# A change to a kernel

A Trainium2 kernel in Tile for eight cores. Each change is traced through the code before it is run; then its result is given, and at the end why.

## The inputs

From the reference program:

~~~python
D_MODEL = 1024
BATCH = 1
SEQ = 256
DEPTH = 2
GRID_W = 64
CTX_LEN = 256
ROPE_THETA = 10000.0
NORM_EPS = 1e-6
NEG_INF = -1e30
Q_BLOCK = 128
HEAD_DIM = 64
A_HEADS = 8
A_KV_HEADS = 2
B_HEADS = 8
B_KV_HEADS = 2
WINDOW = 128
A_Q_W = A_HEADS * HEAD_DIM
A_KV_W = A_KV_HEADS * HEAD_DIM
B_Q_W = B_HEADS * HEAD_DIM
B_KV_W = B_KV_HEADS * HEAD_DIM
EVEN_WIDTHS = (A_Q_W, A_KV_W, A_KV_W, B_Q_W, B_KV_W, B_KV_W)
EVEN_IN_W = sum(EVEN_WIDTHS)
EVEN_OUT_W = (A_HEADS + B_HEADS) * HEAD_DIM
C_HEADS = 8
C_Q_LORA = 384
C_KV_LORA = 256
C_NOPE = 128
C_ROPE = 64
C_V = 128
C_IN_W = C_Q_LORA + C_KV_LORA + C_ROPE
PEER_HEADS = 8
PEER_KEYS = 128
PEER_EXPERTS = PEER_KEYS * PEER_KEYS
PEER_KEY_DIM = 256
PEER_TOPK = 16
PEER_BLOCK = 128
N_EVEN = (DEPTH + 1) // 2
N_ODD = DEPTH // 2
kernel_name = "hybrid_gqa_swa_mla_peer_prefix_dit"
~~~

The reference program's inputs, by name, type and shape, before any split over the cores:

~~~text
x: bfloat16 [1, 256, 1024]
c: bfloat16 [1, 1024]
ctx: bfloat16 [1, 256, 1024]
c_ctx: bfloat16 [1024]
mod_w: bfloat16 [2, 1024, 6144]
mod_b: bfloat16 [2, 6144]
mix_norm: bfloat16 [2, 1024]
ffn_norm: bfloat16 [2, 1024]
even_w_in: bfloat16 [1, 1024, 1536]
even_w_out: bfloat16 [1, 1024, 1024]
a_q_norm: bfloat16 [1, 64]
a_k_norm: bfloat16 [1, 64]
b_q_norm: bfloat16 [1, 64]
b_k_norm: bfloat16 [1, 64]
b_sink: bfloat16 [1, 8]
mla_w_in: bfloat16 [1, 1024, 704]
mla_q_a_norm: bfloat16 [1, 384]
mla_kv_a_norm: bfloat16 [1, 256]
mla_w_uq: bfloat16 [1, 384, 1536]
mla_w_ukv: bfloat16 [1, 256, 2048]
mla_q_nope_norm: bfloat16 [1, 128]
mla_q_rope_norm: bfloat16 [1, 64]
mla_k_nope_norm: bfloat16 [1, 128]
mla_k_rope_norm: bfloat16 [1, 64]
mla_w_out: bfloat16 [1, 1024, 1024]
peer_w_query: bfloat16 [2, 1024, 2048]
peer_sub_keys: bfloat16 [2, 8, 2, 128, 128]
peer_u: bfloat16 [2, 16384, 1024]
peer_v: bfloat16 [2, 16384, 1024]
~~~

## The kernel

This version passes the check below. Parts that the changes do not touch are left out, as marked.

~~~python
import numpy as np
import concourse.bass as bass
from concourse import mybir
# ... lines 4 to 9 stand in the diff
F16 = mybir.dt.float16
F32 = mybir.dt.float32
U32 = mybir.dt.uint32
I32 = mybir.dt.int32
ACT = mybir.ActivationFunctionType
ALU = mybir.AluOpType
AX = mybir.AxisListType
PSUM = bass.MemoryType.PSUM
GROUPS = [list(range(8))]
ALL = ("core_a", "core_b", "hbm")
EPS = 1e-6
NEG = -1e30
def input_shard_spec():
    return {
        "mod_w": (None, None, ALL),
# ... lines 25 to 32 left out
def _rope():
    t = np.arange(256)
    row = (t // 64).astype(np.float32)
    col = (t % 64).astype(np.float32)
# ... lines 37 to 40 left out
    S = np.repeat(s, 2, axis=1)
# ... lines 42 to 51 left out
class K:
    pass
def kernel(tc, ins, outs):
    nc = tc.nc
    V, S, P, T, G = nc.vector, nc.scalar, nc.gpsimd, nc.tensor, nc.gpsimd
    sp = nc.sync
    pid = sp.partition_id()
# ... lines 59 to 73 left out
    msk = np.zeros((2, 128, 2, 256), np.float32)
    for qt in range(2):
        q = qt * 128 + np.arange(128)
        k = np.arange(256)
        msk[1, :, qt, :] = np.where(np.abs(k[None] - q[:, None]) <= 128, 0.0, NEG)
    import ml_dtypes
    d_rope = nc.inline_tensor(rope_np.reshape(256, 128), name="c_rope")
    d_ropo = nc.inline_tensor(rope_own.reshape(512, 128), name="c_ropo")
    d_pc = nc.inline_tensor(pc, name="c_pc")
    d_msk = nc.inline_tensor(msk.reshape(256, 512).astype(ml_dtypes.bfloat16), name="c_msk")
    d_idb = nc.inline_tensor(np.eye(128).astype(ml_dtypes.bfloat16), name="c_idb")
    d_idh = nc.inline_tensor(np.eye(128).astype(np.float16), name="c_idh")
# ... lines 86 to 96 stand in the diff
    ):
        def acc(shape, dt=F32):
            return pacc.tile(shape, dt, name="acc")
        def mm(shape, dt=F32):
            return pmm.tile(shape, dt, name="mm")
        def tr(shape, dt=F32):
            return ptr.tile(shape, dt, name="tr")
        fpool = tc.sbuf_pool(name="front", bufs=1, reuse_waits="tile")
        kp = fpool.__enter__()
        idb = cp.tile([128, 128], BF, name="idb")
        idh = cp.tile([128, 128], F16, name="idh")
        idf = cp.tile([128, 128], F32, name="idf")
        iota = cp.tile([128, 128], F16, name="iota")
        pcs = cp.tile([128, 32], F32, name="pcs")
        vecs = cp.tile([49, 128], BF, name="vecs")
        cc = cp.tile([16, 128], BF, name="cc")
        sp.dma_start(out=idb[:], in_=d_idb[:, :])
        sp.dma_start(out=cc[0:8, :], in_=ins["c"][0].rearrange("(k p) -> k p", p=128))
        sp.dma_start(out=cc[8:16, :], in_=ins["c_ctx"][:].rearrange("(k p) -> k p", p=128))
        sp.dma_start(out=vecs[0:16, :], in_=ins["mix_norm"][:, :].rearrange("l (k p) -> (l k) p", p=128))
        sp.dma_start(out=vecs[16:32, :], in_=ins["ffn_norm"][:, :].rearrange("l (k p) -> (l k) p", p=128))
        sp.dma_start(out=vecs[32:44, :], in_=ins["mod_b"][:, :].rearrange("l (k p) -> (l k) p", p=128))
        sp.dma_start(out=vecs[44:47, :], in_=ins["mla_q_a_norm"][:, :].rearrange("l (k p) -> (l k) p", p=128))
        sp.dma_start(out=vecs[47:49, :], in_=ins["mla_kv_a_norm"][:, :].rearrange("l (k p) -> (l k) p", p=128))
        sp.dma_start(out=idf[:], in_=d_idf[:, :])
        sp.dma_start(out=idh[:], in_=d_idh[:, :])
        modw = wp.tile([128, 8, 768], BF, name="modw", tag="tA")
        for hh in range(2):
            S.dma_start(
                out=modw[:, 4 * hh : 4 * hh + 4, :],
                in_=ins["mod_w"][0, 512 * hh : 512 * hh + 512].rearrange("(k p) n -> p k n", p=128),
            )
# ... lines 129 to 135 stand in the diff
        S_off = [(cb + (pid % 4) * 128, 0, 128), (cb + 512 + ((pid % 4) // 2) * 64, 128, 64), (cb + 640 + ((pid % 4) // 2) * 64, 192, 64)]
        for off, dst, n in S_off:
            sp.dma_start(
                out=win[:, :, dst : dst + n],
                in_=w0[:, bass.ds(off, n)].rearrange("(k p) n -> p k n", p=128),
            )
        rope = cp.tile([128, 2, 2, 64], F32, name="rope")
        sp.dma_start(out=rope[:], in_=d_rope[:, :].rearrange("(t p) (c n) -> p t c n", p=128, c=2))
        mask = cp.tile([128, 2, 256], BF, name="mask")
        sp.dma_start(out=mask[:], in_=d_msk[bass.ds((pid // 4) * 128, 128), :].rearrange("p (t k) -> p t k", t=2))
        gab = cp.tile([128, 4, 64], BF, name="gab")
        for n_, nm in enumerate(["a_q_norm", "b_q_norm", "a_k_norm", "b_k_norm"]):
            sp.dma_start(out=gab[:, n_, :], in_=ins[nm][0:1, :].to_broadcast([128, 64]))
        sink8 = cp.tile([128, 8], BF, name="sink8")
        sp.dma_start(out=sink8[:], in_=ins["b_sink"][0:1, :].to_broadcast([128, 8]))
        xo = kp.tile([64, 1024], BF, name="xo")
        sp.dma_start(out=xo[0:32, :], in_=ins["x"][0, bass.ds(pid * 32, 32), :])
        sp.dma_start(out=xo[32:64, :], in_=ins["ctx"][0, bass.ds(pid * 32, 32), :])
        sp.dma_start(out=iota[:], in_=d_iota[:, :])
        eps = cp.tile([128, 1], F32, name="eps")
# ... lines 156 to 167 stand in the diff
        V.tensor_scalar(e1[:], e1[:], 1.0, None, op0=ALU.add)
        V.reciprocal(e1[:], e1[:])
        V.tensor_tensor(e1[:], e1[:], cc[:], op=ALU.mult)
        slp = tr([128, 16])
        T.transpose(slp[:], e1[:], idf[0:16, 0:16])
        sl = cp.tile([128, 2, 2, 8], F16, name="sl")
        slv = slp[:].rearrange("p (s k) -> p s k", s=2)
        V.tensor_copy(sl[:, 0], slv)
        V.tensor_tensor(sl[:, 1], slv, sl[:, 0], op=ALU.subtract)
        vcp = tr([128, 49], BF)
        T.transpose(vcp[:], vecs[:], idb[0:49, 0:49])
        vc = cp.tile([128, 49], F32, name="vc")
        V.tensor_copy(vc[:], vcp[:])
        mixn = lambda l: vc[:, 8 * l : 8 * l + 8]
# ... lines 182 to 213 stand in the diff
        rstd(rs0[:], ss0[:], 1024, "a")
        xT = wp.tile([128, 8, 512], BF, name="xT", tag="tC")
        for k2 in range(4):
            p = tr([128, 2, 512], BF)
            for kk in range(2):
                for t in range(4):
                    k = 2 * k2 + kk
                    T.transpose(p[:, kk, t * 128 : (t + 1) * 128], xs[:, t, k * 128 : (k + 1) * 128], idb[:])
            if k2 % 2:
                V.tensor_copy(xT[:, 2 * k2 : 2 * k2 + 2, :], p[:])
            else:
                S.copy(xT[:, 2 * k2 : 2 * k2 + 2, :], p[:])
        xop = tr([128, 8, 64], BF)
        for k in range(8):
            T.transpose(xop[:, k, :], xo[:, k * 128 : (k + 1) * 128], idb[0:64, 0:64])
# ... lines 229 to 251 left out
        V.tensor_tensor(gg[:], gg[:], gt[:], op=ALU.add)
        Cg = cp.tile([128, 2, 3, 64], F32, name="Cg")
        Sg = cp.tile([128, 2, 3, 64], F32, name="Sg")
        gx = cp.tile([128, 3, 64], F32, name="gx")
# ... lines 256 to 262 left out
        snk = cp.tile([128, 2], F32, name="snk")
        sn16 = cp.tile([128, 2, 8], F32, name="sn16")
        V.tensor_tensor(sn16[:], pcs[:, 2:18].rearrange("p (h j) -> p h j", h=2), sink8[:].unsqueeze(1).to_broadcast([128, 2, 8]), op=ALU.mult)
        V.tensor_reduce(snk[:], sn16[:], axis=AX.X, op=ALU.add)
# ... lines 267 to 272 stand in the diff
            for hl in range(2):
                for k in range(8):
                    T.matmul(p[:], lhsT=hT[:, hl, k, t * 128 : (t + 1) * 128], rhs=win[:, k, :], start=(hl == 0 and k == 0), stop=(hl == 1 and k == 7))
            V.scalar_tensor_tensor(qkv[:, t, :], p[:], rs0[:, t : t + 1], swb[:, t // 2, :], op0=ALU.mult, op1=ALU.add)
        vhl = kp.tile([128, 2, 4, 64], F16, name="vhl")
        V.tensor_copy(vhl[:, 0], qkv[:, :, 192:256])
        V.tensor_tensor(vhl[:, 1], qkv[:, :, 192:256], vhl[:, 0], op=ALU.subtract)
# ... lines 280 to 282 left out
        V.tensor_reduce(ssq[:], sq[:].rearrange("p t (h d) -> p t h d", d=64), axis=AX.X, op=ALU.add)
# ... lines 284 to 293 left out
        V.tensor_tensor(r1[:, 0:2], r1[:, 0:2], r2[:], op=ALU.add)
        qn = kp.tile([128, 4, 2, 2, 64], F32, name="qn")
        V.tensor_tensor(qn[:, :, 0], r1[:, :, 0:2, :], rsq[:, :, 0:2].unsqueeze(3).to_broadcast([128, 4, 2, 64]), op=ALU.mult)
        for d in range(2):
            V.tensor_tensor(qn[:, :, 1, d, :], r1[:, :, 2, :], rsq[:, :, 2:3].to_broadcast([128, 4, 64]), op=ALU.mult)
        qkT = kp.tile([128, 2, 512], F32, name="qkT")
        for w in range(2):
            p = tr([128, 512])
            for t in range(4):
                T.transpose(p[:, t * 128 : (t + 1) * 128], qn[:, t, w].rearrange("p a b -> p (a b)"), idf[:])
            if w:
# ... lines 305 to 310 stand in the diff
            hs = slice(64 * h, 64 * h + 64)
            for qt in range(2):
                p = acc([128, 512])
                T.matmul(p[:], lhsT=qkT[hs, 0, qt * 128 : qt * 128 + 128], rhs=qkT[hs, 1, :], start=True, stop=False, skip_group_check=True)
                T.matmul(p[:, 0:256], lhsT=idb[:], rhs=mask[:, qt, :], start=False, stop=True, skip_group_check=True)
                V.reduce_max(mx[:, h, qt : qt + 1], p[:], axis=AX.X)
                sps[h, qt] = p[:]
            p = mm([128, 2, 256])
# ... lines 319 to 321 left out
            V.reduce_max(mx[:, h, 2:4], p[:], axis=AX.X)
        nm = kp.tile([128, 2, 4], F32, name="nm")
        snb = snk[:].unsqueeze(2).to_broadcast([128, 2, 4])
        V.tensor_tensor(mx[:], mx[:], snb, op=ALU.max)
        V.tensor_scalar(nm[:], mx[:], -1.0, None, op0=ALU.mult)
        es = kp.tile([128, 2, 4], F32, name="es")
# ... lines 328 to 334 stand in the diff
                S.activation(pr[:, h, qt, 0:n], sps[h, qt], ACT.Exp, bias=nm[:, h, qt : qt + 1], accum_out=zz[:, h, qt : qt + 1])
        V.tensor_tensor(zz[:], zz[:], es[:], op=ALU.add)
        V.reciprocal(zz[:], zz[:])
        pT = wp.tile([128, 2, 6, 256], F16, name="pT", tag="tA")
        for h in range(2):
            for qt in range(4):
                n = 512 if qt < 2 else 256
                V.tensor_scalar(pr[:, h, qt, 0:n], pr[:, h, qt, 0:n], zz[:, h, qt : qt + 1], None, op0=ALU.mult)
                nk = n // 128
                p = tr([128, 4, 128], F16)
                for kt in range(nk):
                    T.transpose(p[:, kt, :], pr[:, h, qt, kt * 128 : (kt + 1) * 128], idh[:])
                k0 = 0 if qt < 2 else 4
                dst = pT[:, h, k0 : k0 + nk, (qt % 2) * 128 : (qt % 2) * 128 + 128]
                if qt % 2:
                    V.tensor_copy(dst, p[:, 0:nk, :])
                else:
                    S.copy(dst, p[:, 0:nk, :])
        op = mm([128, 512])
# ... lines 354 to 362 left out
        opv = op[:].rearrange("p (s c t) -> p s c t", s=2, c=8)
        for s in range(2):
            sl_ = slice(32 * s, 32 * s + 32)
            S.copy(osd[:, :, 0, sl_], opv[:, s])
# ... lines 367 to 372 stand in the diff
            for mi in range(4):
                m = 4 * mh + mi
                for r in range(8):
                    T.matmul(p[:, mi, :], lhsT=wout[:, r, m * 128 : (m + 1) * 128], rhs=orc[:, r, :], start=(r == 0), stop=(r == 7))
            V.tensor_reduce(att[:, 4 * mh : 4 * mh + 4, :], p[:].rearrange("p m (h t) -> p m t h", h=2), axis=AX.X, op=ALU.add)
        def gated_add(dst, x, g, y, nt):
            ns = g.shape[2]
            v = lambda a: a.rearrange("p k (s t) -> p k s t", s=ns)
            tmp = st.tile([128, 8, 64], F32, name="gtmp")
            tv = tmp[:, :, 0:nt]
            V.tensor_tensor(v(tv), v(y), g.unsqueeze(3).to_broadcast([128, 8, ns, nt // ns]), op=ALU.mult)
            V.tensor_tensor(dst, x, tv, op=ALU.add)
        def norm_mod(dst, x, a, b, nt, tag):
            ns = a.shape[2]
            v = lambda q: q.rearrange("p k (s t) -> p k s t", s=ns)
            sqt = st.tile([128, 8, 64], F32, name="gtmp")
            sv = sqt[:, :, 0:nt]
            V.tensor_tensor(sv, x, x, op=ALU.mult)
            p = tr([128, 64])
            for k in range(8):
                T.matmul(p[:, 0:nt], lhsT=ones[:], rhs=sv[:, k, :], start=(k == 0), stop=(k == 7))
            rs = st.tile([128, 64], F32, name="rsn")
            rstd(rs[:, 0:nt], p[:, 0:nt], 1024, "n%d" % nt)
            V.tensor_tensor(dst, x, rs[:, 0:nt].unsqueeze(1).to_broadcast([128, 8, nt]), op=ALU.mult)
            V.tensor_tensor(v(dst), v(dst), a.unsqueeze(3).to_broadcast([128, 8, ns, nt // ns]), op=ALU.mult)
# ... lines 398 to 447 stand in the diff
                n = 0
                for hl in range(hls):
                    for k in range(8):
                        T.matmul(ps[:, 0:NT], lhsT=w.wq[:, k, p_ * 128 : (p_ + 1) * 128], rhs=h2r[:, :, hl, k, :], start=(n == 0), stop=(n == 8 * hls - 1))
                        n += 1
                qo = [qT[:, z, p_, 0:NT].rearrange("p (g s q) -> p s g q", s=8, g=ntt) for z in range(2)]
                qi = ps[:, 0:NT].rearrange("p (s g q) -> p s g q", s=8, g=ntt)
                S.copy(qo[0], qi)
                V.tensor_tensor(qo[1], qi, qo[0], op=ALU.subtract)
            sv = []
            for tt in range(ntt):
                if tt % 2 == 0:
                    ps = mm([128, 2, 2, 128])
                for p_ in range(2):
                    for hl in range(2):
                        lt = qT[:, hl, p_, 128 * tt : 128 * tt + 128]
                        T.matmul(ps[:, tt % 2, p_, :], lhsT=lt, rhs=w.kT[:, p_, :], start=(hl == 0), stop=(hl == 1))
# ... lines 465 to 479 stand in the diff
            cand = kp.tile([128, 4, NC_], F32, name="cand")
            code = kp.tile([128, 4, NC_], F32, name="code")
            for dst, src in ((cand, v16), (code, xf)):
                for a0, a1 in ((0, 1), (1, 2), (2, 3), (3, 4), (4, 5), (5, 8), (8, 16)):
                    off, n = crows[a0][1], crows[a0][2]
                    na = a1 - a0
                    V.tensor_tensor(
                        dst[:, 0:ntt, off : off + n * na].rearrange("p t (a b) -> p t a b", a=na),
                        src[:, 0:ntt, 0, a0:a1].unsqueeze(3).to_broadcast([128, ntt, na, n]),
                        src[:, 0:ntt, 1, 0:n].unsqueeze(2).to_broadcast([128, ntt, na, n]),
                        op=ALU.add,
# ... lines 491 to 493 left out
            c2 = kp.tile([128, 4, NC_], F32, name="c2")
            for tt in range(ntt):
                V.max(bv[:, tt, 0:8], cand[:, tt, :])
                V.max_index(bx[:, tt, 0:8], bv[:, tt, 0:8], cand[:, tt, :])
                V.match_replace(c2[:, tt, :], bv[:, tt, 0:8], cand[:, tt, :], -3.0e38)
                V.max(bv[:, tt, 8:16], c2[:, tt, :])
                V.max_index(bx[:, tt, 8:16], bv[:, tt, 8:16], c2[:, tt, :])
            bxf = kp.tile([128, 4, 16], F16, name="bxf")
# ... lines 502 to 511 stand in the diff
            V.tensor_scalar(cj[:, 0, 0:ntt], ci[:, 0:ntt], 7, None, op0=ALU.arith_shift_right)
            V.tensor_scalar(cj[:, 1, 0:ntt], ci[:, 0:ntt], 127, None, op0=ALU.bitwise_and)
            snd = kp.tile([128, 4, 3, 16], F16, name="snd")
            for q in range(2):
                V.tensor_copy(snd[:, 0:ntt, q, :], cj[:, q, 0:ntt])
            be = kp.tile([128, 4, 16], F32, name="be")
            bs = kp.tile([128, 4], F32, name="bs")
            V.tensor_tensor(be[:, 0:ntt], bv[:, 0:ntt], bv[:, 0:ntt, 0:1].to_broadcast([128, ntt, 16]), op=ALU.subtract)
            S.activation(be[:, 0:ntt], be[:, 0:ntt], ACT.Exp)
            V.tensor_reduce(bs[:, 0:ntt], be[:, 0:ntt], axis=AX.X, op=ALU.add)
            V.reciprocal(bs[:, 0:ntt], bs[:, 0:ntt])
            V.tensor_tensor(snd[:, 0:ntt, 2, :], be[:, 0:ntt], bs[:, 0:ntt].unsqueeze(2).to_broadcast([128, ntt, 16]), op=ALU.mult)
            rcv_ = kp.tile([16, 12, 8, 16], F16, name="rcv")
# ... lines 525 to 600 stand in the diff
        for o_, nm_, n_ in ((0, "mla_q_nope_norm", 128), (128, "mla_q_rope_norm", 64), (192, "mla_k_nope_norm", 128), (320, "mla_k_rope_norm", 64)):
            sp.dma_start(out=gm_[:, o_ : o_ + n_], in_=ins[nm_][0:1, :].to_broadcast([128, n_]))
        scl = 192.0**-0.5
        gqs = cp.tile([128, 192], F32, name="gqs")
        V.tensor_scalar(gqs[:], gm_[:, 0:192], scl, None, op0=ALU.mult)
        gks = cp.tile([128, 192], F32, name="gks")
        V.tensor_copy(gks[:], gm_[:, 192:384])
        Cq = cp.tile([128, 2, 64], F32, name="Cq")
        Sq = cp.tile([128, 2, 64], F32, name="Sq")
# ... lines 610 to 612 left out
            V.tensor_tensor(Sq[:, t, 0::2], rope[:, t, 1, 0::2], gpe[:, 1::2], op=ALU.mult)
            V.tensor_tensor(Sq[:, t, 1::2], rope[:, t, 1, 1::2], gpe[:, 0::2], op=ALU.mult)
        Co = cp.tile([64, 2, 64], F32, name="Co")
        gko = gks[0:64, 128:192]
# ... lines 617 to 622 stand in the diff
        V.tensor_copy(h3h[:], h3[:])
        pa = mm([64, 384])
        pb = mm([64, 320])
        for k in range(8):
            T.matmul(pa[:], lhsT=h3h[:, k, :], rhs=mwin[:, k, 0:384], start=(k == 0), stop=(k == 7))
        for k in range(8):
            T.matmul(pb[:], lhsT=h3h[:, k, :], rhs=mwin[:, k, 384:704], start=(k == 0), stop=(k == 7))
        ss3 = kp.tile([64, 3], F32, name="ss3")
        rs3 = kp.tile([64, 3], F32, name="rs3")
        for q, (ap, n) in enumerate(((pa[:], 384), (pb[:, 0:256], 256), (pb[:, 256:320], 64))):
            S.activation(junk[0:64, 0:n], ap, ACT.Square, accum_out=ss3[:, q : q + 1], scale=float(n) ** -0.5)
        rstd(rs3[:], ss3[:], 1, "c")
        cn = kp.tile([64, 704], F16, name="cn")
        S.activation(cn[:, 0:384], pa[:], ACT.Copy, scale=rs3[:, 0:1])
# ... lines 637 to 642 left out
        V.tensor_tensor(cn[:, 640:704], kr[:, 0], kr[:, 1], op=ALU.add)
        csd = kp.tile([128, 288], F16, name="csd")
        V.memset(csd[64:128, 224:288], 0.0)
        ps = tr([128, 288], F16)
        for k in range(3):
            T.transpose(ps[:, 32 * k : 32 * k + 32], cn[0:32, 128 * k : 128 * k + 128], idh[0:32, 0:32])
        for k in range(2):
            T.transpose(ps[:, 96 + 64 * k : 160 + 64 * k], cn[:, 384 + 128 * k : 512 + 128 * k], idh[0:64, 0:64])
        T.transpose(ps[0:64, 224:288], cn[:, 640:704], idh[0:64, 0:64])
# ... lines 652 to 659 stand in the diff
        V.tensor_copy(cka[:].rearrange("p k (r t) -> p r k t", r=8), ca[:, :, 96:224].rearrange("p r (k t) -> p r k t", k=2))
        ssm = kp.tile([128, 8], F32, name="ssm")
        rsm = kp.tile([128, 8], F32, name="rsm")
        qps, kps = [], []
        for qt in range(2):
            p = mm([128, 192])
            for k in range(3):
                T.matmul(p[:], lhsT=cqa[:, k, 128 * qt : 128 * qt + 128], rhs=wuq[:, k, :], start=(k == 0), stop=(k == 2))
            S.activation(junk[:, 0:128], p[:, 0:128], ACT.Square, accum_out=ssm[:, qt : qt + 1], scale=128.0**-0.5)
            S.activation(junk[:, 0:64], p[:, 128:192], ACT.Square, accum_out=ssm[:, 2 + qt : 3 + qt], scale=0.125)
            qps.append(p)
        for kt in range(4):
            p = acc([128, 256])
# ... lines 673 to 695 left out
        ps = tr([128, 2, 256], F16)
# ... lines 697 to 701 left out
        ps = tr([128, 512], F16)
# ... lines 703 to 709 left out
        for qt in range(2):
# ... lines 711 to 714 left out
            S.activation(pr1[:, qt], p[:], ACT.Exp, bias=m8[:, qt : qt + 1], accum_out=z8[:, qt : qt + 1])
            V.reciprocal(z8[:, qt : qt + 1], z8[:, qt : qt + 1])
            V.tensor_scalar(pr1[:, qt], pr1[:, qt], z8[:, qt : qt + 1], None, op0=ALU.mult)
            ps = tr([128, 4, 128], F16)
            for kt in range(4):
                T.transpose(ps[:, kt], pr1[:, qt, 128 * kt : 128 * kt + 128], idh[:])
            if qt:
                V.tensor_copy(pT1[:, :, 128 * qt : 128 * qt + 128], ps[:])
            else:
                S.copy(pT1[:, :, 128 * qt : 128 * qt + 128], ps[:])
        p = mm([128, 256])
        for kt in range(4):
            T.matmul(p[:], lhsT=vt1[:, kt], rhs=pT1[:, kt], start=(kt == 0), stop=(kt == 3))
        os1 = kp.tile([128, 8, 32], F16, name="os1")
# ... lines 729 to 734 stand in the diff
                T.matmul(p[:, m, :], lhsT=mwo[:, r, m * 128 : (m + 1) * 128], rhs=or1[:, r, :], start=(r == 0), stop=(r == 7))
        lat = lambda g: g[:, :, 0:1]
# ... lines 737 to 746 stand in the diff
        for mh in range(2):
            p = mm([32, 512])
# ... lines 749 to 754 stand in the diff
~~~

## The check

Each version is built for the chip and then run in the instruction-level simulator with its race detector on. The run must end, and the outputs must be finite and agree with the reference within bounds. A version can fail by a data race, a semaphore race, a deadlock, NaN or inf, wrong values, a read of memory that it has not written, or a refusal by the build. The simulator fills memory that was never written with NaN and refuses most reads of bytes that still belong to an earlier tile. Tile gives a tile its slot at its first write; tiles of one tag take their slots in the order in which the code first writes them, while other ready work may be reordered; a deadlock over slots is found when the kernel is built.

## Change 1, to the kernel above

~~~diff
--- before.py
+++ after.py
@@ -4,6 +4,7 @@
 from concourse.kernels.custom_comms.mesh import (
     tile_mesh_allgather_device,
     tile_mesh_alltoall_device,
+    tile_mesh_einops_device,
     tile_mesh_reducescatter_device,
 )
 BF = mybir.dt.bfloat16
@@ -86,11 +87,12 @@
     d_idf = nc.inline_tensor(np.eye(128).astype(np.float32), name="c_idf")
     d_iota = nc.inline_tensor(np.tile(np.arange(128), (128, 1)).astype(np.float16), name="c_iota")
     crows, NC_ = _cand()
+    d_io8 = nc.inline_tensor(np.tile(np.repeat(np.arange(128), 8), (128, 1)).astype(np.float16), name="c_io8")
     with (
         tc.sbuf_pool(name="const", bufs=1) as cp,
         tc.sbuf_pool(name="wts", bufs=1) as wp,
         tc.sbuf_pool(name="state", bufs=1) as st,
-        tc.sbuf_pool(name="ust", bufs=2) as up,
+        tc.sbuf_pool(name="ust", bufs=9) as up,
         tc.psum_pool(name="pacc", bufs=4) as pacc,
         tc.psum_pool(name="pmm", bufs=2) as pmm,
         tc.psum_pool(name="ptr", bufs=2) as ptr,
@@ -129,7 +131,7 @@
         xs = wp.tile([128, 4, 1024], BF, name="xs", tag="tD")
         sp.dma_start(out=xs[:, 0:2, :], in_=ins["x"][0].rearrange("(t p) d -> p t d", p=128))
         sp.dma_start(out=xs[:, 2:4, :], in_=ins["ctx"][0].rearrange("(t p) d -> p t d", p=128))
-        sp.dma_start(out=pcs[:], in_=d_pc[bass.ds(pid, 1), :].partition_broadcast(128) if False else d_pc[bass.ds(pid, 1), :].to_broadcast([128, 32]))
+        sp.dma_start(out=pcs[:], in_=d_pc[bass.ds(pid, 1), :].to_broadcast([128, 32]))
         win = kp.tile([128, 8, 256], BF, name="win")
         cb = (pid // 4) * 768
         w0 = ins["even_w_in"][0]
@@ -156,12 +158,18 @@
         V.memset(eps[:], EPS)
         ones = cp.tile([128, 128], F32, name="ones")
         V.memset(ones[:], 1.0)
+        nhalf = cp.tile([128, 64], F32, name="nhalf")
+        V.memset(nhalf[:], -0.5)
         def rstd(dst, ss, n, tag):
             sh = list(ss.shape)
             t = st.tile(sh, F32, name="ln_" + tag)
-            p = sh[0]
-            S.activation(t[:], ss, ACT.Ln, bias=eps[0:p, :], scale=1.0 / n)
-            S.activation(dst, t[:], ACT.Exp, scale=-0.5)
+            V.tensor_scalar(t[:], ss, 1.0 / n, EPS, op0=ALU.mult, op1=ALU.add)
+            e = nhalf[0 : sh[0], :]
+            if len(sh) == 3:
+                e = e[:, 0 : sh[1] * sh[2]].rearrange("p (a b) -> p a b", a=sh[1])
+            else:
+                e = e[:, 0 : sh[1]]
+            G.tensor_tensor(dst, t[:], e, op=ALU.pow)
         e1 = cp.tile([16, 128], F32, name="e1")
         V.tensor_scalar(e1[:], cc[:], -1.0, 80.0, op0=ALU.mult, op1=ALU.min)
         S.activation(e1[:], e1[:], ACT.Exp)
@@ -182,32 +190,72 @@
         ffnn = lambda l: vc[:, 16 + 8 * l : 24 + 8 * l]
         def bc(ap, shape):
             return ap.to_broadcast(shape)
-        def mods(l):
+        def mods_local(l, mw):
             ps = tr([128, 6, 4])
             for b in range(6):
                 for k in range(8):
-                    T.matmul(ps[:, b, :], lhsT=modw[:, k, b * 128 : (b + 1) * 128], rhs=sl[:, :, :, k].rearrange("p a b -> p (a b)"), start=(k == 0), stop=(k == 7))
+                    T.matmul(ps[:, b, :], lhsT=mw[:, k, b * 128 : (b + 1) * 128], rhs=sl[:, :, :, k].rearrange("p a b -> p (a b)"), start=(k == 0), stop=(k == 7))
             ms = cp.tile([128, 6, 2], F32, name="ms%d" % l)
             V.tensor_reduce(ms[:], ps[:].rearrange("p b (h s) -> p b s h", h=2), axis=AX.X, op=ALU.add)
             V.tensor_tensor(ms[:], ms[:], vc[:, 32 + 6 * l : 38 + 6 * l].unsqueeze(2).to_broadcast([128, 6, 2]), op=ALU.add)
-            ma = cp.tile([128, 8, 12], F32, name="ma%d" % l)
-            tile_mesh_allgather_device(tc, ma[:], ms[:].rearrange("p a b -> p (a b)"), "R p f -> S p R f", replica_groups=GROUPS)
-            m = ma[:].rearrange("p r (b s) -> p (r b) s", s=2)
+            return ms
+        def mods_all(l, ma, E):
+            m = ma.rearrange("p r (b s) -> p (r b) s", s=2)
             am = cp.tile([128, 8, 2], F32, name="am%d" % l)
             af = cp.tile([128, 8, 2], F32, name="af%d" % l)
-            V.tensor_scalar(am[:], m[:, 8:16, :], 1.0, None, op0=ALU.add)
-            V.tensor_tensor(am[:], am[:], mixn(l).unsqueeze(2).to_broadcast([128, 8, 2]), op=ALU.mult)
-            V.tensor_scalar(af[:], m[:, 32:40, :], 1.0, None, op0=ALU.add)
-            V.tensor_tensor(af[:], af[:], ffnn(l).unsqueeze(2).to_broadcast([128, 8, 2]), op=ALU.mult)
+            E.tensor_scalar(am[:], m[:, 8:16, :], 1.0, None, op0=ALU.add)
+            E.tensor_tensor(am[:], am[:], mixn(l).unsqueeze(2).to_broadcast([128, 8, 2]), op=ALU.mult)
+            E.tensor_scalar(af[:], m[:, 32:40, :], 1.0, None, op0=ALU.add)
+            E.tensor_tensor(af[:], af[:], ffnn(l).unsqueeze(2).to_broadcast([128, 8, 2]), op=ALU.mult)
             o = K()
             o.am, o.af, o.sm, o.gm, o.sf, o.gf = am[:], af[:], m[:, 0:8, :], m[:, 16:24, :], m[:, 24:32, :], m[:, 40:48, :]
             return o
-        m0 = mods(0)
-        S.dma_start(out=(modw1 := wp.tile([128, 8, 768], BF, name="modw1", tag="tB"))[:], in_=ins["mod_w"][1].rearrange("(k p) n -> p k n", p=128))
-        modw = modw1
-        m1 = mods(1)
+        ms0 = mods_local(0, modw)
+        ma0 = cp.tile([128, 8, 12], F32, name="ma0")
+        tile_mesh_allgather_device(tc, ma0[:], ms0[:].rearrange("p a b -> p (a b)"), "R p f -> S p R f", replica_groups=GROUPS)
+        m0 = mods_all(0, ma0[:], V)
+        def load_u(l, gate):
+            raws = []
+            for i2 in range(8):
+                u = up.tile([128, 2, 1024], BF, name="u")
+                if gate is not None and i2 == 0:
+                    V.tensor_copy(u[0:1, 0, 0:1], gate)
+                sp.dma_start(out=u[:], in_=ins["peer_u"][l, 256 * i2 : 256 * i2 + 256].rearrange("(i j) d -> j i d", j=128))
+                raws.append(u)
+            return raws
+        def trans_u(u, vec):
+            ut = up.tile([128, 2, 8, 128], BF, name="u")
+            for ii in range(2):
+                p = tr([128, 8, 128], BF)
+                for k in range(8):
+                    T.transpose(p[:, k, :], u[:, ii, k * 128 : (k + 1) * 128], idb[:])
+                if vec and ii:
+                    V.tensor_copy(ut[:, ii], p[:])
+                else:
+                    S.copy(ut[:, ii], p[:])
+            return ut
+        def load_v(l, mg):
+            v = wp.tile([128, 16, 512], BF, name="v%d" % mg)
+            for i4 in range(2):
+                sp.dma_start(out=v[:, 8 * i4 : 8 * i4 + 8, :], in_=ins["peer_v"][l, 1024 * i4 : 1024 * i4 + 1024, 512 * mg : 512 * mg + 512].rearrange("(i j) d -> j i d", j=128))
+            return v
+        def load_q(l):
+            wq = wp.tile([128, 8, 256], BF, name="wq")
+            sp.dma_start(out=wq[:], in_=ins["peer_w_query"][l].rearrange("(k p) n -> p k n", p=128))
+            sk = wp.tile([128, 2, 128], BF, name="sk")
+            sp.dma_start(out=sk[:], in_=ins["peer_sub_keys"][l, 0].rearrange("a n k -> n a k"))
+            return wq, sk
+        def trans_q(sk):
+            kT = wp.tile([128, 2, 128], BF, name="kT")
+            p = tr([128, 2, 128], BF)
+            for a in range(2):
+                T.transpose(p[:, a, :], sk[:, a, :], idb[:])
+            V.tensor_copy(kT[:], p[:])
+            return kT
+        raw0 = load_u(0, ma0[0:1, 0, 0:1])
+        uts0 = []
         ss0 = kp.tile([128, 4], F32, name="ss0")
-        junk = cp.tile([128, 1024], BF, name="junk")
+        junk = kp.tile([128, 1024], BF, name="junk")
         for t in range(4):
             S.activation(junk[:], xs[:, t, :], ACT.Square, accum_out=ss0[:, t : t + 1])
         rs0 = kp.tile([128, 4], F32, name="rs0")
@@ -267,6 +315,12 @@
         V.tensor_tensor(snk[:], snk[:], pcs[:, 18:20], op=ALU.add)
         wout = wp.tile([128, 8, 1024], BF, name="wout", tag="tC")
         sp.dma_start(out=wout[:], in_=ins["even_w_out"][0].rearrange("(r p) n -> p r n", p=128))
+        modw1 = wp.tile([128, 8, 768], BF, name="modw1", tag="tD")
+        sp.dma_start(out=modw1[:], in_=ins["mod_w"][1].rearrange("(k p) n -> p k n", p=128))
+        io8 = cp.tile([128, 128, 8], F16, name="io8")
+        sp.dma_start(out=io8[:], in_=d_io8[:, :].rearrange("p (a b) -> p a b", b=8))
+        wq0, sk0 = load_q(0)
+        vv0 = [load_v(0, mg) for mg in range(2)]
         qkv = kp.tile([128, 4, 256], F32, name="qkv")
         for t in range(4):
             p = mm([128, 256])
@@ -305,6 +359,8 @@
                 V.tensor_copy(qkT[:, w, :], p[:])
             else:
                 S.copy(qkT[:, w, :], p[:])
+        for c in range(4):
+            uts0.append(trans_u(raw0[c], False))
         mx = kp.tile([128, 2, 4], F32, name="mx")
         sps = {}
         for h in range(2):
@@ -328,7 +384,7 @@
         V.tensor_tensor(es[:], snb, mx[:], op=ALU.subtract)
         S.activation(es[:], es[:], ACT.Exp)
         zz = kp.tile([128, 2, 4], F32, name="zz")
-        pr = wp.tile([128, 2, 4, 512], F16, name="pr", tag="tB")
+        pr = wp.tile([128, 2, 4, 512], F16, name="pr", tag="tB0")
         for h in range(2):
             for qt in range(4):
                 n = 512 if qt < 2 else 256
@@ -367,6 +423,10 @@
             V.tensor_tensor(osd[:, :, 1, sl_], opv[:, s], osd[:, :, 0, sl_], op=ALU.subtract)
         orc = kp.tile([128, 8, 128], F16, name="orc")
         tile_mesh_alltoall_device(tc, orc[:], osd[:].rearrange("p c h t -> p c (h t)"), replica_groups=GROUPS)
+        ms1 = mods_local(1, modw1)
+        kT0 = trans_q(sk0)
+        for c in range(4, 8):
+            uts0.append(trans_u(raw0[c], True))
         att = st.tile([128, 8, 64], F32, name="att", tag="h2")
         for mh in range(2):
             p = mm([128, 4, 128])
@@ -398,50 +458,31 @@
             V.tensor_tensor(v(dst), v(dst), b.unsqueeze(3).to_broadcast([128, 8, ns, nt // ns]), op=ALU.add)
         x1 = st.tile([128, 8, 64], F32, name="x1")
         gated_add(x1[:], xst[:], m0.gm, att[:], 64)
-        def load_peer(l):
-            o = K()
-            o.wq = wp.tile([128, 8, 256], BF, name="wq")
-            sp.dma_start(out=o.wq[:], in_=ins["peer_w_query"][l].rearrange("(k p) n -> p k n", p=128))
-            sk = wp.tile([128, 2, 128], BF, name="sk")
-            sp.dma_start(out=sk[:], in_=ins["peer_sub_keys"][l, 0].rearrange("a n k -> n a k"))
-            o.kT = wp.tile([128, 2, 128], BF, name="kT")
-            p = tr([128, 2, 128], BF)
-            for a in range(2):
-                T.transpose(p[:, a, :], sk[:, a, :], idb[:])
-            V.tensor_copy(o.kT[:], p[:])
-            o.uT = wp.tile([128, 16, 8, 128], BF, name="uT")
-            o.v = wp.tile([128, 16, 1024], BF, name="vv")
-            for i2 in range(8):
-                u = up.tile([128, 2, 1024], BF, name="u")
-                sp.dma_start(out=u[:], in_=ins["peer_u"][l, 256 * i2 : 256 * i2 + 256].rearrange("(i j) d -> j i d", j=128))
-                for ii in range(2):
-                    p = tr([128, 8, 128], BF)
-                    for k in range(8):
-                        T.transpose(p[:, k, :], u[:, ii, k * 128 : (k + 1) * 128], idb[:])
-                    if ii:
-                        V.tensor_copy(o.uT[:, 2 * i2 + ii], p[:])
-                    else:
-                        S.copy(o.uT[:, 2 * i2 + ii], p[:])
-            for i4 in range(4):
-                sp.dma_start(out=o.v[:, 4 * i4 : 4 * i4 + 4, :], in_=ins["peer_v"][l, 512 * i4 : 512 * i4 + 512].rearrange("(i j) d -> j i d", j=128))
-            return o
         def peer(l, w, h2, nt, hls):
             with tc.sbuf_pool(name="peer%d" % l, bufs=1, reuse_waits="tile") as kp:
                 return peer_(kp, l, w, h2, nt, hls)
         def peer_(kp, l, w, h2, nt, hls):
             NT = 8 * nt
             ntt = nt // 16
-            nb = max(1, ntt // 2)
-            h2s = kp.tile([128, 2, 8, 64], F16, name="h2s")
-            h2f = h2s[:].rearrange("p a b c -> p (a b c)")[:, 0 : hls * 8 * nt]
-            h2v = h2f.rearrange("p (a k t) -> p a k t", a=hls, k=8)
+            np_ = nt // 32
+            nx = 24 if l == 0 else 0
+            h2s = kp.tile([128, 1024 + 24], F16, name="h2s")
+            nh = hls * 8 * nt
+            h2f = h2s[:, 0 : nh + nx]
+            h2v = h2s[:, 0:nh].rearrange("p (a k t) -> p a k t", a=hls, k=8)
             V.tensor_copy(h2v[:, 0], h2)
             if hls == 2:
                 V.tensor_tensor(h2v[:, 1], h2, h2v[:, 0], op=ALU.subtract)
-            h2a_ = wp.tile([128, 8, 1024], F16, name="h2a", tag="tD")
-            h2a = h2a_[:].rearrange("p a b -> p (a b)")[:, 0 : 8 * hls * 8 * nt].rearrange("p (r f) -> p r f", r=8)
+            if l == 0:
+                m1f = ms1[:].rearrange("p a b -> p (a b)")
+                V.tensor_copy(h2s[:, nh : nh + 12], m1f)
+                V.tensor_tensor(h2s[:, nh + 12 : nh + 24], m1f, h2s[:, nh : nh + 12], op=ALU.subtract)
+            h2a_ = wp.tile([128, 8 * 1048], F16, name="h2a", tag="tD")
+            h2a = h2a_[:, 0 : 8 * (nh + nx)].rearrange("p (r f) -> p r f", r=8)
             tile_mesh_allgather_device(tc, h2a, h2f, "R p f -> S p R f", replica_groups=GROUPS)
-            h2r = h2a.rearrange("p r (a k t) -> p r a k t", a=hls, k=8)
+            h2r = h2a[:, :, 0:nh].rearrange("p r (a k t) -> p r a k t", a=hls, k=8)
+            if l == 0:
+                G.tensor_tensor(ma1[:], h2a[:, :, nh : nh + 12], h2a[:, :, nh + 12 : nh + 24], op=ALU.add)
             qT = kp.tile([128, 2, 2, 512], F16, name="qTp")
             for p_ in range(2):
                 ps = mm([128, 512])
@@ -465,15 +506,15 @@
                     sv.append(ps[:, tt % 2, p_, :])
             v16 = kp.tile([128, 4, 2, 16], F32, name="v16")
             x16 = kp.tile([128, 4, 2, 16], U32, name="x16")
-            s2 = kp.tile([128, 8, 128], F32, name="s2")
             for tt in range(ntt):
                 for p_ in range(2):
                     r = 2 * tt + p_
                     V.max(v16[:, tt, p_, 0:8], sv[r])
                     V.max_index(x16[:, tt, p_, 0:8], v16[:, tt, p_, 0:8], sv[r])
-                    V.match_replace(s2[:, r, :], v16[:, tt, p_, 0:8], sv[r], -3.0e38)
-                    V.max(v16[:, tt, p_, 8:16], s2[:, r, :])
-                    V.max_index(x16[:, tt, p_, 8:16], v16[:, tt, p_, 8:16], s2[:, r, :])
+                    s2 = kp.tile([128, 128], F32, name="s2", bufs=2)
+                    V.match_replace(s2[:], v16[:, tt, p_, 0:8], sv[r], -3.0e38)
+                    V.max(v16[:, tt, p_, 8:16], s2[:])
+                    V.max_index(x16[:, tt, p_, 8:16], v16[:, tt, p_, 8:16], s2[:])
             xf = kp.tile([128, 4, 2, 16], F32, name="xf")
             V.tensor_copy(xf[:, 0:ntt], x16[:, 0:ntt])
             V.tensor_scalar(xf[:, 0:ntt, 0, :], xf[:, 0:ntt, 0, :], 128.0, None, op0=ALU.mult)
@@ -502,10 +543,11 @@
             V.tensor_copy(bxf[:, 0:ntt], bx[:, 0:ntt])
             cd = kp.tile([128, 4, 16], F32, name="cd")
             for tt in range(ntt):
-                eq = kp.tile([128, 16, NC_], F32, name="eq", bufs=2)
-                V.tensor_tensor(eq[:], iota[:, 0:NC_].unsqueeze(1).to_broadcast([128, 16, NC_]), bxf[:, tt, :].unsqueeze(2).to_broadcast([128, 16, NC_]), op=ALU.is_equal)
-                V.tensor_tensor(eq[:], eq[:], code[:, tt, :].unsqueeze(1).to_broadcast([128, 16, NC_]), op=ALU.mult)
-                V.tensor_reduce(cd[:, tt, :], eq[:], axis=AX.X, op=ALU.add)
+                eq = kp.tile([128, NC_, 16], F16, name="eq", bufs=2)
+                ex = kp.tile([128, NC_, 16], F32, name="ex", bufs=2)
+                V.tensor_tensor(eq[:].rearrange("p c (a b) -> p c a b", a=2), io8[:, 0:NC_, :].unsqueeze(2).to_broadcast([128, NC_, 2, 8]), bxf[:, tt, :].rearrange("p (a b) -> p a b", a=2).unsqueeze(1).to_broadcast([128, NC_, 2, 8]), op=ALU.is_equal)
+                G.tensor_tensor(ex[:], eq[:], code[:, tt, :].unsqueeze(2).to_broadcast([128, NC_, 16]), op=ALU.mult)
+                V.tensor_reduce(cd[:, tt, :], ex[:].rearrange("p c k -> p k c"), axis=AX.X, op=ALU.add)
             ci = kp.tile([128, 4, 16], I32, name="ci")
             cj = kp.tile([128, 2, 4, 16], I32, name="cj")
             V.tensor_copy(ci[:, 0:ntt], cd[:, 0:ntt])
@@ -525,76 +567,90 @@
             rcv = rcv_[:, 0 : 3 * ntt]
             from concourse.kernels.custom_comms.mesh import tile_mesh_einops_device
             tile_mesh_einops_device(tc, rcv, snd[:, 0:ntt].rearrange("p t x k -> p (t x) k"), rearrange="R (S q) a k -> S q a R k", sizes={"S": 8}, replica_groups=GROUPS)
-            ijg = kp.tile([128, 3, 64], F32, name="ijg")
+            ijg = kp.tile([128, 3, 64], F16, name="ijg")
             ps = tr([128, 3, 64], F16)
             for x in range(3):
                 for tt in range(ntt):
                     T.transpose(ps[:, x, tt * 16 : tt * 16 + 16], rcv[:, 3 * tt + x].rearrange("q r k -> q (r k)"), idh[0:16, 0:16])
             V.tensor_copy(ijg[:, :, 0:nt], ps[:, :, 0:nt])
-            gs_ = wp.tile([128, 8, 1024], F16, name="gs", tag="tB")
-            gs = gs_[:].rearrange("p a b -> p (a b)")[:, 0 : 128 * nt].rearrange("p (s f) -> p s f", s=8)
-            gsv = gs.rearrange("p s (i t) -> p s i t", i=16)
-            for t4 in range(nt // 4):
-                p0 = kp.tile([128, 4, 128], F16, name="p0", bufs=2)
-                p1 = kp.tile([128, 4, 128], F16, name="p1", bufs=2)
-                for q in range(4):
-                    t = 4 * t4 + q
-                    V.tensor_scalar(p0[:, q, :], iota[:], ijg[:, 0, t : t + 1], None, op0=ALU.is_equal)
-                    V.tensor_scalar(p1[:, q, :], iota[:], ijg[:, 1, t : t + 1], ijg[:, 2, t : t + 1], op0=ALU.is_equal, op1=ALU.mult)
-                ps = mm([128, 4, 128])
-                for q in range(4):
-                    T.matmul(ps[:, q, :], lhsT=p1[:, q, :], rhs=p0[:, q, :], start=True, stop=True)
-                S.copy(gsv[:, :, :, 4 * t4 : 4 * t4 + 4], ps[:].rearrange("p q (s i) -> p s i q", s=8))
-            gr_ = wp.tile([128, 8, 1024], F16, name="gr", tag="tC")
-            gr = gr_[:].rearrange("p a b -> p (a b)")[:, 0 : 128 * nt].rearrange("p (s f) -> p s f", s=8)
-            tile_mesh_alltoall_device(tc, gr, gs, replica_groups=GROUPS)
-            grv = gr.rearrange("p r (i t) -> p i r t", i=16)
+            grv = []
+            gr_ = wp.tile([128, np_, 8, 512], F16, name="gr", tag="tC")
+            for pt in range(np_):
+                gs = wp.tile([128, 8, 512], F16, name="gs", tag="tB%d" % pt)
+                gsv = gs[:].rearrange("p s (i t) -> p s i t", i=16)
+                for g in range(4):
+                    t0 = 32 * pt + 8 * g
+                    p0 = kp.tile([128, 128, 8], F16, name="p0", bufs=2)
+                    p1 = kp.tile([128, 128, 8], F16, name="p1", bufs=2)
+                    col = lambda x, a, n: ijg[:, x, t0 + a : t0 + a + n].unsqueeze(1).to_broadcast([128, 128, n])
+                    V.tensor_tensor(p1[:], io8[:], col(1, 0, 8), op=ALU.is_equal)
+                    (G if g == 1 else V).tensor_tensor(p1[:], p1[:], col(2, 0, 8), op=ALU.mult)
+                    V.tensor_tensor(p0[:], io8[:], col(0, 0, 8), op=ALU.is_equal)
+                    for q4 in range(2):
+                        ps = mm([128, 4, 128])
+                        for q in range(4):
+                            T.matmul(ps[:, q, :], lhsT=p1[:, :, 4 * q4 + q], rhs=p0[:, :, 4 * q4 + q], start=True, stop=True)
+                        S.copy(gsv[:, :, :, 8 * g + 4 * q4 : 8 * g + 4 * q4 + 4], ps[:].rearrange("p q (s i) -> p s i q", s=8))
+                gr = gr_[:, pt]
+                tile_mesh_alltoall_device(tc, gr, gs[:], replica_groups=GROUPS)
+                grv.append(gr.rearrange("p r (i t) -> p i r t", i=16))
             A = wp.tile([128, 16, 512], BF, name="A", tag="tA")
             for i in range(16):
                 ps = acc([128, 512])
                 for k in range(8):
-                    T.matmul(ps[:, 0:NT], lhsT=w.uT[:, i, k, :], rhs=h2r[:, :, 0, k, :], start=(k == 0), stop=(k == 7))
+                    T.matmul(ps[:, 0:NT], lhsT=w.uts[i // 2][:, i % 2, k, :], rhs=h2r[:, :, 0, k, :], start=(k == 0), stop=(k == 7))
                 S.activation(A[:, i, 0:NT], ps[:, 0:NT], ACT.Gelu)
-            for i in range(16):
-                av = A[:, i, 0:NT].rearrange("p (r t) -> p r t", r=8)
-                V.tensor_tensor(av, av, grv[:, i], op=ALU.mult)
-            ys_ = wp.tile([128, 8, 512], F16, name="ys", tag="tB")
-            ys = ys_[:].rearrange("p a b -> p (a b)")[:, 0 : 64 * nt].rearrange("p (s f) -> p s f", s=8)
-            ysv = ys.rearrange("p s (m t) -> p s m t", m=8)
-            for mh in range(2):
-                pss = [acc([128, 512]) for _ in range(4)]
+            av = lambda i, pt: A[:, i, 0:NT].rearrange("p (r t) -> p r t", r=8)[:, :, 32 * pt : 32 * pt + 32]
+            for pt in range(np_):
                 for i in range(16):
+                    V.tensor_tensor(av(i, pt), av(i, pt), grv[pt][:, i], op=ALU.mult)
+            nx_ = K()
+            if l == 0:
+                nx_.mwin = wp.tile([128, 8, 704], BF, name="mwin", tag="tD")
+                V.tensor_copy(nx_.mwin[0:1, 0, 0:1], grv[np_ - 1][0:1, 0, 0, 0:1])
+                sp.dma_start(out=nx_.mwin[:], in_=ins["mla_w_in"][0].rearrange("(k p) n -> p k n", p=128))
+                nx_.wuq = wp.tile([128, 3, 192], BF, name="wuq")
+                sp.dma_start(out=nx_.wuq[:], in_=ins["mla_w_uq"][0].rearrange("(k p) n -> p k n", p=128))
+                nx_.wukv = wp.tile([128, 2, 256], BF, name="wukv")
+                sp.dma_start(out=nx_.wukv[:], in_=ins["mla_w_ukv"][0].rearrange("(k p) n -> p k n", p=128))
+                nx_.raw1 = load_u(1, None)
+                nx_.w1 = K()
+                nx_.w1.wq, nx_.sk1 = load_q(1)
+                nx_.mwo = wp.tile([128, 8, 1024], BF, name="mwo", tag="tC")
+                sp.dma_start(out=nx_.mwo[:], in_=ins["mla_w_out"][0].rearrange("(r p) n -> p r n", p=128))
+            yr = st.tile([128, 2, 4, nt], F16, name="yr%d" % l)
+            for mg in range(2):
+                ys = wp.tile([128, 8, 4, nt], F16, name="ys", tag="tB%d" % mg)
+                for pt in range(np_):
+                    pss = [acc([128, 256]) for _ in range(4)]
+                    for i in range(16):
+                        for mi in range(4):
+                            T.matmul(pss[mi][:], lhsT=w.v[mg][:, i, mi * 128 : (mi + 1) * 128], rhs=av(i, pt), start=(i == 0), stop=(i == 15))
                     for mi in range(4):
-                        m = 4 * mh + mi
-                        T.matmul(pss[mi][:, 0:NT], lhsT=w.v[:, i, m * 128 : (m + 1) * 128], rhs=A[:, i, 0:NT], start=(i == 0), stop=(i == 15))
-                for mi in range(4):
-                    m = 4 * mh + mi
-                    src = pss[mi][:, 0:NT].rearrange("p (s t) -> p s t", s=8)
-                    if mi % 2:
-                        V.tensor_copy(ysv[:, :, m, :], src)
-                    else:
-                        S.copy(ysv[:, :, m, :], src)
-            yr_ = st.tile([128, 512], F16, name="yr")
-            yr = yr_[:, 0 : 8 * nt]
-            tile_mesh_reducescatter_device(tc, yr, ys, "R p S f -> S p f", replica_groups=GROUPS, op=ALU.add)
-            return yr.rearrange("p (m t) -> p m t", m=8)
-        w0_ = load_peer(0)
+                        dst = ys[:, :, mi, 32 * pt : 32 * pt + 32]
+                        src = pss[mi][:].rearrange("p (s t) -> p s t", s=8)
+                        if mi % 2:
+                            V.tensor_copy(dst, src)
+                        else:
+                            S.copy(dst, src)
+                if l == 0 and mg == 0:
+                    nx_.w1.v = [load_v(1, 0)]
+                tile_mesh_reducescatter_device(tc, yr[:, mg].rearrange("p a b -> p (a b)"), ys[:].rearrange("p s a b -> p s (a b)"), "R p S f -> S p f", replica_groups=GROUPS, op=ALU.add)
+            return yr[:].rearrange("p g m t -> p (g m) t"), nx_
         h2 = st.tile([128, 8, 64], F32, name="h2")
         norm_mod(h2[:], x1[:], m0.af, m0.sf, 64, "f0")
         fpool.__exit__(None, None, None)
-        y0 = peer(0, w0_, h2[:], 64, 2)
+        w0_ = K()
+        w0_.wq, w0_.kT, w0_.uts, w0_.v = wq0, kT0, uts0, vv0
+        ma1 = cp.tile([128, 8, 12], F32, name="ma1")
+        y0, mw = peer(0, w0_, h2[:], 64, 2)
+        m1 = mods_all(1, ma1[:], G)
         x2 = st.tile([128, 8, 64], F32, name="x2", tag="xst")
         gated_add(x2[:], x1[:], m0.gf, y0, 64)
         mpool = tc.sbuf_pool(name="mla", bufs=1, reuse_waits="tile")
         kp = mpool.__enter__()
-        mwin = wp.tile([128, 8, 704], BF, name="mwin", tag="tD")
-        sp.dma_start(out=mwin[:], in_=ins["mla_w_in"][0].rearrange("(k p) n -> p k n", p=128))
-        wuq = wp.tile([128, 3, 192], BF, name="wuq")
-        sp.dma_start(out=wuq[:], in_=ins["mla_w_uq"][0].rearrange("(k p) n -> p k n", p=128))
-        wukv = wp.tile([128, 2, 256], BF, name="wukv")
-        sp.dma_start(out=wukv[:], in_=ins["mla_w_ukv"][0].rearrange("(k p) n -> p k n", p=128))
-        mwo = wp.tile([128, 8, 1024], BF, name="wout", tag="tC")
-        sp.dma_start(out=mwo[:], in_=ins["mla_w_out"][0].rearrange("(r p) n -> p r n", p=128))
+        mwin, wuq, wukv, mwo, raw1, w1_ = mw.mwin, mw.wuq, mw.wukv, mw.mwo, mw.raw1, mw.w1
+        w1_.kT = trans_q(mw.sk1)
         ropo = cp.tile([64, 2, 64], F32, name="ropo")
         sp.dma_start(out=ropo[:], in_=d_ropo[bass.ds(pid * 64, 64), :].rearrange("p (c n) -> p c n", c=2))
         gm_ = cp.tile([128, 384], BF, name="gmla")
@@ -617,6 +673,7 @@
         V.tensor_tensor(Co[:, 0], ropo[:, 0, :], gko, op=ALU.mult)
         V.tensor_tensor(Co[:, 1, 0::2], ropo[:, 1, 0::2], gko[:, 1::2], op=ALU.mult)
         V.tensor_tensor(Co[:, 1, 1::2], ropo[:, 1, 1::2], gko[:, 0::2], op=ALU.mult)
+        junk = kp.tile([128, 384], BF, name="junk")
         h3 = st.tile([128, 8, 64], F32, name="h2")
         norm_mod(h3[:], x2[:], m1.am, m1.sm, 64, "m1")
         h3h = kp.tile([128, 8, 64], F16, name="h3h")
@@ -652,8 +709,10 @@
         V.tensor_tensor(csd[:, 0:96].rearrange("p (k t) -> p k t", k=3), ps[:, 0:96].rearrange("p (k t) -> p k t", k=3), vc[:, 44:47].unsqueeze(2).to_broadcast([128, 3, 32]), op=ALU.mult)
         V.tensor_tensor(csd[:, 96:224].rearrange("p (k t) -> p k t", k=2), ps[:, 96:224].rearrange("p (k t) -> p k t", k=2), vc[:, 47:49].unsqueeze(2).to_broadcast([128, 2, 64]), op=ALU.mult)
         S.copy(csd[0:64, 224:288], ps[0:64, 224:288])
+        w1_.uts = [trans_u(raw1[c], True) for c in range(4)]
         ca = kp.tile([128, 8, 288], F16, name="ca")
         tile_mesh_allgather_device(tc, ca[:], csd[:], "R p f -> S p R f", replica_groups=GROUPS)
+        w1_.v.append(load_v(1, 1))
         cqa = kp.tile([128, 3, 256], F16, name="cqa")
         V.tensor_copy(cqa[:].rearrange("p k (r t) -> p r k t", r=8), ca[:, :, 0:96].rearrange("p r (k t) -> p r k t", k=3))
         cka = kp.tile([128, 2, 512], F16, name="cka")
@@ -729,6 +788,7 @@
         V.tensor_copy(os1[:], p[:].rearrange("p (s t) -> p s t", s=8))
         or1 = kp.tile([128, 8, 32], F16, name="or1")
         tile_mesh_alltoall_device(tc, or1[:], os1[:], replica_groups=GROUPS)
+        w1_.uts += [trans_u(raw1[c], True) for c in range(4, 8)]
         p = mm([128, 8, 32])
         for m in range(8):
             for r in range(8):
@@ -737,10 +797,9 @@
         x3 = st.tile([128, 8, 32], F32, name="x3")
         gated_add(x3[:], x2[:, :, 0:32], lat(m1.gm), p[:], 32)
         mpool.__exit__(None, None, None)
-        w1_ = load_peer(1)
         h4 = st.tile([128, 8, 32], F32, name="h4", tag="h2")
         norm_mod(h4[:], x3[:], lat(m1.af), lat(m1.sf), 32, "f1")
-        y1 = peer(1, w1_, h4[:], 32, 1)
+        y1, _ = peer(1, w1_, h4[:], 32, 1)
         x4 = st.tile([128, 8, 32], F32, name="x4")
         gated_add(x4[:], x3[:], lat(m1.gf), y1, 32)
         xf_ = st.tile([32, 1024], BF, name="xfin")
@@ -749,6 +808,6 @@
             for mi in range(4):
                 T.transpose(p[:, mi * 128 : (mi + 1) * 128], x4[:, 4 * mh + mi, :], idf[:])
             V.tensor_copy(xf_[:, 512 * mh : 512 * mh + 512], p[:])
-        xg = wp.tile([32, 8, 1024], BF, name="xg", tag="tB")
+        xg = wp.tile([32, 8, 1024], BF, name="xg", tag="tA")
         tile_mesh_allgather_device(tc, xg[:], xf_[:], "R p f -> S p R f", replica_groups=GROUPS)
         sp.dma_start(out=out[0].rearrange("(r p) d -> p r d", r=8), in_=xg[:])
~~~

### Trace

1. Hunks in order.
 - Import of `tile_mesh_einops_device` at the top; new constant `d_io8` [128,1024] F16.
 - Pool `ust`: bufs 2 to 9. The dead branch in the `pcs` load goes.
 - `nhalf` [128,64] is added; `rstd` becomes V affine plus G `pow`.
 - `mods` is split into `mods_local` and `mods_all`; `load_u`, `trans_u`, `load_v`, `load_q`, `trans_q` are new; `junk` moves from `cp` to `kp`.
 - `modw1` moves to tag tD after `xs`; `io8`, `wq0`, `sk0`, `vv0` load early.
 - `pr` goes to tag tB0; `trans_u` calls are spread out; `ms1`, `kT0` are computed mid-attention.
 - `peer_`: 24 extra columns carry `ms1`; `s2`, `eq`, `ex`, `p0`, `p1`, `ijg` change; `gs`, `gr`, `ys`, `yr` are split by `pt` or `mg`; next weights are prefetched.
 - The MLA section takes its weights from `nx_`; `xg` moves to tA.

2. `rstd`. `V.tensor_scalar(t[:], ss, 1.0 / n, EPS, ...)` may read PSUM (`norm_mod` passes `p`), which VectorE may do. `G.tensor_tensor(dst, t[:], e, op=ALU.pow)` reads `t` (pool `st`) and `nhalf` (pool `cp`). Does G touch PSUM? The printed destinations `rs0`, `rs`, `rs3` are SBUF tiles, so no. Value: (ss/n + 1e-6)^-0.5, as before. Width: 4, 3 and 64 columns all fit in 64; a 3-D shape takes `sh[1]*sh[2]` columns. The Trainium skill does not list `pow` for GpSimd's elementwise add path, so its support is a small remaining risk.

3. Slots of tag "u", nine of 4096 B. `load_u(0, ...)` first-writes eight raws: slots 0 to 7. `trans_u(raw0[0])` writes its `ut` in slot 8; its last transpose frees slot 0, and `ut` 1 takes it. Middle trip: `ut` 4 takes the slot of raw 3. Last: `ut` 7 takes that of raw 6, and raw 7's slot is then free. So eight `uts` plus one free slot remain. Could `load_u(1, None)` block? Raw1[0] takes the free slot; the other seven wait for `uts` whose last readers are the A matmuls, written above `load_u(1, None)`. Layer 1 then has eight raws and one free slot, and the same chain runs. With eight buffers it would have locked; nine suffice.

4. Contents of `uts`. Chunk i2 holds two blocks: `u[:, ii]` is block 2*i2+ii. `w.uts[i // 2][:, i % 2, k, :]` for i=0 is chunk 0 block 0; for i=9 chunk 4 block 1; for i=15 chunk 7 block 1. This equals the old `uT[:, i, k, :]`. The gate copy into `u[0:1, 0, 0:1]` is overwritten by the following DMA to the same tile, a tracked overlap.

5. Other tags.
 - tD: `xs`, `modw1`, `h2a`, `mwin`, `h2a`. `modw1` is read by `mods_local(1, modw1)`, before `peer`. `mwin`'s first write comes after the matmuls on `h2r` and the G add into `ma1`.
 - tC: `xT`, `wout`, `gr`, `mwo`, `gr`. `mwo`'s load is written after every `grv` product.
 - tB0: `pr`, `gs`, `ys`; tB1: `gs`, `ys`. Each `gs` is finished by its own alltoall.
 - tA ends `A`, `A`, `xg`, with `A` consumed before `xg`.
 - v0: `load_v(1, 0)` sits after both `pt` trips of mg=0. v1: `load_v(1, 1)` comes after peer 0 has ended.
 - `sk`, `wq`, `kT` of layer 1 follow all layer 0 readers.
 Could a load waiting on the sp queue block its own release? Each waits only on work written earlier that needs no later sp load, so no cycle appears.

6. `ma1` and names. `h2s` holds nh=1024 plus 24. `m1f` (12 columns) is stored high at 1024:1036 and the remainder at 1036:1048, so `ma1` is restored to about 22 bits. The gathered row is 1048 and `h2a_` has 8*1048. For l=1, nh=256 and nx=0. `ma1` is assigned before `peer(0, ...)`; `mods_all(1, ma1[:], G)` comes after it. `ms1` is written before. `junk`: front uses the `kp` one, and the MLA makes its own 384 wide, equal to the largest printed slice.

7. Candidate decode. `io8[p, a, b]` = a, since the constant is `np.repeat(np.arange(128), 8)`. `eq[p, c, k]` compares c with `bxf[k]`; the 2x8 split rebuilds k in 0..15. `ex` multiplies by `code[c]` in F32; the reduction over c gives `cd[k]`. Codes up to 16383 stay in F32, and `eq` is 0 or 1 in F16. All G operands are SBUF. Each `s2` of 512 B is used within one trip, bufs=2.

8. One-hot loop. pt=0, g=0: t0=0, `p1[:, j, t]`=(j==index)*weight for t 0..7. q4=1, q=3 takes column 7 and writes gsv column 7. pt=1, g=3: t0=56, last token 63, gsv column 31. `gsv` has 32 token columns for each of 16 i, 512 in all. Layer 1 has np_=1 and tokens 0..31. Indices below 128 and the F16 weights lose nothing, as `ps` was F16 already. Strided SBUF operands with a step of 8 elements keep partitions in dim 0, so they are legal.

9. Output. `av(i, pt)` is [128,8,32], matching `grv[pt][:, i]`. Each `pss[mi]` is 256 F32 in its own bank, four `acc` buffers; groups interleave over mi but never share a bank, so the `first_mm` clearing of a whole bank that the Trainium skill describes under PSUM does no harm. `ys[:, :, mi, 32*pt:...]` is fully written: 4 mi by np_ trips. `yr` as "(g m)" gives m = 4*mg+mi, the old order.

10. Space in layer 0's peer, bytes per partition. wp: 16384 (tA) + 16384 (tB0, tB1) + 16384 (tC) + 16768 (tD) + 32768 (v) + 4096 + 512 + 512 + 1152 + 1024 = 105984. up: 36864. Peer pool, with 50 candidates assumed because `_cand` is not printed: about 34700. const about 18000 and state about 14700 by the printed tiles. The sum is near 210300 against about 208 KiB, tight, with const tiles unseen. Against the passing version: up +28672, `uT` -32768, tD +384, const about +256, state +512, peer about +4300, so roughly +1.3 KB. Is there a further cost? `hT`'s allocation is left out; if it carried the bare tag tB, that tag would cost 16 KiB more and not fit. The printed lines do not show this.

11. Correction to step 5: tA and tD may also hold `hT`. If `hT` precedes `modw1` in tD, its readers are the qkv matmuls, whose `win` load is issued earlier on sp, so a wait there still ends.

12. Weighing. No ordering, index or slot fault was found. The riskiest new access is the reuse of "u" slots by raw and transposed tiles, closed by `bufs=9` and the order of `load_u(1, None)` after the A matmuls. What remains is build space, and `pow` on GpSimd. The forecast is a pass, with a build refusal as the main alternative.

Verdict before the run: it passes the check (chance of passing: 71 in 100).

### Result

The version passed the check.

## Why change 1 passed

A near version produced NaN or inf:

~~~text
concourse.bass_interp.WorkerFailure: Worker process crashed during simulation: 1 (exit code 1), 3 (exit code 1), 7 (exit code 1)
Worker 1 raised bass_rust.NonfiniteError: h2s_1014 has 39 nan elements, 0.029073234732824426%
(The other workers' errors are in this exception's `raised`, and on stderr.)
~~~

From that version to this one:

~~~diff
--- before.py
+++ after.py
@@ -475,5 +475,7 @@
                 V.tensor_tensor(h2v[:, 1], h2, h2v[:, 0], op=ALU.subtract)
             if l == 0:
-                V.tensor_copy(h2s[:, nh : nh + 24].bitcast(F32), ms1[:].rearrange("p a b -> p (a b)"))
+                m1f = ms1[:].rearrange("p a b -> p (a b)")
+                V.tensor_copy(h2s[:, nh : nh + 12], m1f)
+                V.tensor_tensor(h2s[:, nh + 12 : nh + 24], m1f, h2s[:, nh : nh + 12], op=ALU.subtract)
             h2a_ = wp.tile([128, 8 * 1048], F16, name="h2a", tag="tD")
             h2a = h2a_[:, 0 : 8 * (nh + nx)].rearrange("p (r f) -> p r f", r=8)
@@ -481,5 +483,5 @@
             h2r = h2a[:, :, 0:nh].rearrange("p r (a k t) -> p r a k t", a=hls, k=8)
             if l == 0:
-                G.tensor_copy(ma1[:], h2a[:, :, nh : nh + 24].bitcast(F32))
+                G.tensor_tensor(ma1[:], h2a[:, :, nh : nh + 12], h2a[:, :, nh + 12 : nh + 24], op=ALU.add)
             qT = kp.tile([128, 2, 2, 512], F16, name="qTp")
             for p_ in range(2):
~~~

The fragile place is the 24 extra columns of `h2s`, which carry `ms1` inside an F16 tile. The near version wrote F32 words there through `h2s[:, nh : nh + 24].bitcast(F32)`. Read as F16, each word is two halves, and the low half is arbitrary mantissa bits. Where a half has its exponent field all ones and a nonzero fraction, it is an F16 NaN, although the F32 number is finite.

The message fits: "h2s_1014 has 39 nan elements, 0.029073234732824426%" is 39 of 128 × 1048 = 134144, the whole tile taken as F16. It names the tile, not the instruction; the read by the allgather is likely where it was met.

This version writes `V.tensor_copy(h2s[:, nh : nh + 12], m1f)` and then the remainder by `op=ALU.subtract`. Both are real F16 numbers, finite as long as `ms1` fits F16. `G.tensor_tensor(ma1[:], ..., op=ALU.add)` rebuilds the F32 value closely, not bit for bit. The same `ms1` passing here shows that the NaNs came from the view.

The rule, a finiteness test of these bytes read as F16, comes from the message. An allgather that only moves bytes would leave the F32 words intact, so harm on a chip is unlikely (not run).

The trace in hindsight. The forecast was right, but the trace missed the risk that the near run shows. Step 6 describes the split correctly and values it only for precision ("about 22 bits"); it never asks whether all 1048 columns are finite as F16.

Step 10's "peer about +4300" is false: with its assumed 50 candidates and `h2s` padded to 32 bytes, 64 - 3072 + 3200 + 4096 - 384 = 3904, so the net is 960, not "+1.3 KB". Step 3's "With eight buffers it would have locked" is not shown: two `tr` buffers can take both blocks of a raw tile before `ut` is first written (not run).

Steps 10 and 11 rest on left-out lines (`hT`, the candidate count). The pass settles build space, `pow` on GpSimd and nine slots under this check.

To carry over. When F32 data is packed into an F16 tile through a bitcast to share a collective, check whether the halves read as F16 can be NaN or inf. A high part plus a remainder in F16 keeps every element finite if the values fit F16.
